# A change to a kernel

A Trainium2 kernel in raw Bass. Each change is traced through the code before it is run; then its result is given, and at the end why.

## The inputs

From the reference program:

~~~python
D_MODEL = 2048
BATCH = 1
SEQ = 256
DEPTH = 1
EPS = 1e-6
SSD_WIDTH = D_MODEL // 2
SSD_HEAD_DIM = 64
SSD_HEADS = SSD_WIDTH // SSD_HEAD_DIM
SSD_GROUPS = 2
SSD_STATE = 128
SSD_CONV = 4
SSD_CHUNK = 128
ATT_WIDTH = D_MODEL - SSD_WIDTH
ATT_HEAD_DIM = 128
ATT_HEADS = ATT_WIDTH // ATT_HEAD_DIM
ATT_KV_HEADS = 4
IDX_HEADS = 16
IDX_HEAD_DIM = 64
IDX_TOPK_MAX = 256
Q_BLOCK = 128
D_FF = 4 * D_MODEL
MIX_WIDTH = SSD_WIDTH + ATT_WIDTH
DT_COL_SCALE = 0.1
N_Z = SSD_WIDTH
N_BC = SSD_GROUPS * SSD_STATE
CONV_CH = SSD_WIDTH + 2 * N_BC
N_DT = SSD_HEADS
N_Q = ATT_HEADS * ATT_HEAD_DIM
N_KV = ATT_KV_HEADS * ATT_HEAD_DIM
N_QI = IDX_HEADS * IDX_HEAD_DIM
N_KI = IDX_HEAD_DIM
N_WI = IDX_HEADS
IN_SIZES = (N_Z, CONV_CH, N_DT, N_Q, N_KV, N_KV, N_QI, N_KI, N_WI)
IN_WIDTH = N_Z + CONV_CH + N_DT + N_Q + 2 * N_KV + N_QI + N_KI + N_WI
NSA_HEADS = 8
NSA_KV_GROUPS = 2
NSA_HPG = NSA_HEADS // NSA_KV_GROUPS
NSA_HEAD_DIM = 128
NSA_WIDTH = NSA_HEADS * NSA_HEAD_DIM
def setup_inputs(seed=0):
    out = dict(first_inputs(seed))
    for name, value in second_inputs(seed + 1).items():
        if name != "x":
            out[name + "_2"] = value
    return out
def setup_inputs(seed=0):
    import zlib
    import numpy as np
    out = dict(_drawn_inputs(seed))
    spreads = {}
    factors = {'conv_b': 6.872,
     'g_ssd': 4.369,
     'g_q': 8.0,
     'g_k': 8.0,
     'g_kidx': 4.367,
     'g_mlp': 3.142,
     'ln1_w_2': 8.0,
     'cmp_pe_k_2': 114.632,
     'cmp_pe_v_2': 145.752,
     'cmp_w1_k_2': 2.863,
     'cmp_w2_k_2': 3.009,
     'gdn_norm_w_2': 23.385,
     'ln2_w_2': 17.614,
     'ln_f_w_2': 21.956,
     'rel_table_2': 20.045}
    for name, (base, spread) in spreads.items():
        noise = np.random.default_rng([zlib.crc32(name.encode()), seed]).standard_normal(out[name].shape)
        drawn = base * np.exp(spread * noise) if base else spread * noise
        out[name] = jnp.asarray(drawn.astype(out[name].dtype))
    for name, factor in factors.items():
        out[name] = (out[name] * factor).astype(out[name].dtype)
    return out
~~~

## The kernel

This version passes the check below. Parts that the changes do not touch are left out, as marked.

~~~python
from contextlib import ExitStack
import numpy as np
import concourse.bass as bass
from concourse import mybir
F32 = mybir.dt.float32
F32R = mybir.dt.float32r
ALU = mybir.AluOpType
ACT = mybir.ActivationFunctionType
AX_X = mybir.AxisListType.X
P = 128
D = 2048
S = 256
KD = D // P
FF = 4 * D
EPS = 1e-6
NEG = -1e30
PICKED = -3e38
SSD_W, SSD_HEADS, SSD_GROUPS = 1024, 16, 2
# ... lines 19 to 21 left out
IDX_HEADS, IDX_DIM, TOPK = 16, 64, 64
Z_T, XBC_T, Q_T, K_T, QI_T = 8, 12, 8, 4, 8
NSA_HEADS, NSA_GROUPS = 8, 2
CMP_STRIDE, CMP_BLOCK, N_CMP, CMP_HID = 16, 32, 15, 256
# ... lines 26 to 29 left out
BLOCK = 512
# ... lines 31 to 34 left out
UNITS = 4
ARENA = 18128
X_AT = ARENA - KD * S
# ... lines 38 to 104 left out
MERGE_BEFORE = [("gate", 0, 3), ("gate", 0, 4), ("gate", 0, 5), ("proj", 0, 0), ("proj", 0, 1), ("proj", 0, 2),
                ("proj", 0, 3), ("proj", 0, 4), ("gate", 0, 6), ("proj", 0, 5), ("gate", 0, 7), ("proj", 0, 6),
                ("proj", 0, 7), ("gate", 1, 0), ("gate", 1, 1), ("gate", 1, 2)]
MERGE_BEHIND = [item for s in range(5) for item in (("proj", 1, s), ("gate", 1, s + 3))] + [
    ("proj", 1, s) for s in (5, 6, 7)]
# ... lines 110 to 127 stand in the diff
        out[name] = n
        n += counts[which]
# ... lines 130 to 133 left out
def rounds(n):
    for _ in range(n):
        yield
# ... lines 137 to 148 left out
def drain(*gens):
    for _ in together(*gens):
        pass
def split(ap, n):
    return ap.rearrange("p (a b) -> p a b", a=n)
def wide(ap, n):
    return ap.unsqueeze(2).to_broadcast([ap.shape[0], ap.shape[1], n])
def over(ap, n):
    return ap.unsqueeze(1).to_broadcast([ap.shape[0], n, ap.shape[1]])
def pair(buf, j):
    return buf[:, 2 * j * S:(2 * j + 2) * S]
def tile(buf, k):
    return buf[:, k * S:(k + 1) * S]
def weight_order(t):
    order, turns = [], []
    def add(name, first, n, in_turns=False):
        if in_turns:
            turns.append(len(order))
# ... lines 167 to 173 stand in the diff
                    ("w_out_att", 8), ("w_out_ssd", 8)):
        add(name, 0, n)
    mlp("w_up", "w_down")
# ... lines 177 to 216 left out
def build(nc, t_in, x_out, bias_rows, x_kept):
    with ExitStack() as ctx:
# ... lines 219 to 222 left out
        def sem(name):
            return ctx.enter_context(nc.semaphore(name))
# ... lines 225 to 231 left out
        ones = sb("ones", [P, P])
        vecs = sb("vecs", [P, sum(VECS.values())])
        eps = sb("eps", [P, 2])
        arena = sb("arena", [P, ARENA])
        psum = [ctx.enter_context(nc.psum_tensor(f"bank{i}", [P, 512], F32)) for i in range(8)]
        xT = arena[:, X_AT:ARENA]
        h_hi, h_lo, mix_hi, mix_lo = hn[:, 0, :], hn[:, 1, :], mix[:, 0, :], mix[:, 1, :]
        hn2, mix2, h2_hi, h2_lo, mix2_hi, mix2_lo = mix, hn, mix_hi, mix_lo, h_hi, h_lo
        def mat(name):
            i = MATS.index(name)
            return mats[:, i * P:(i + 1) * P]
        vec_at, at = {}, 0
# ... lines 244 to 248 left out
        def places(at, *sizes):
            out = []
            for n in sizes:
                assert at + n <= ARENA
                out.append(arena[:, at:at + n])
                at += n
            return out, at
# ... lines 256 to 269 left out
        (state_T, xdt0, xdt1, xds, b_tok, cb00, cb01, cb10, cb11, dec0, dec1, c_dec, ysq0, ysq1, gate_root), at = places(
            kept_1, 1024, 1024, 1024, 1024, 2 * P, P, P, P, P, 512, 512, 512, 512, 512, 512)
# ... lines 272 to 279 stand in the diff
        first_half_at = NSA_HEADS * S
        kv_raw = arena[:, first_half_at:first_half_at + 8 * S]
        bias3, gab3 = split(bias, NSA_HEADS), split(gab, 2)
        (w_cmp2, vsvw, sqc, sqd, root_2, conv_acc_2), shared_at = places(keep2, 4 * P, 1024, 512, 512, 512, 512)
        sq_2 = [sqc, sqd]
        blocks, _ = places(shared_at, CMP_BLOCK * 2 * N_CMP, CMP_BLOCK * 2 * N_CMP)
        (hid0, hid1, kcmpT, vcmp, pc0, pc1, cst, nst0, nst1), at = places(
            shared_at + 2 * 512 + 2 * 640, 4 * N_CMP, 4 * N_CMP, 2 * N_CMP, 2 * P, NSA_HEADS * 7, NSA_HEADS * N_CMP,
            3 * NSA_HEADS, 4, 4)
        assert at <= X_AT
        hid, p_cmp = [hid0, hid1], [pc0, pc1]
        blocks_r = [split(mix2[:, m, 8 * S:8 * S + CMP_BLOCK * 4 * N_CMP], CMP_BLOCK) for m in range(2)]
        hid_rows = [buf[0:4 * N_CMP, 0:CMP_HID] for buf in blocks]
        (np0, np1, npt0, npt1), _ = places(shared_at, 512, 512, 640, 640)
# ... lines 294 to 302 left out
        (state, conv_acc_3, d_all), at = places(0, HALF_HEADS * P, 512, 512)
        assert at <= first_half_at
        (eg,), at = places(keep2, HALF_HEADS * S)
# ... lines 306 to 314 left out
        (gdn_in1, gdn_z1), _ = places(at, 3 * HALF_HEADS * S, HALF_HEADS * S)
# ... lines 316 to 341 left out
        (x_tok0, x_tok1, ln_rows, tok_sq0, tok_sq1, tok_ss, tok_sum), _ = places(2816, D, D, D, BLOCK, BLOCK, 8, 2)
        x_tok, tok_sq = [x_tok0, x_tok1], [tok_sq0, tok_sq1]
        def block_of(c, n):
            return x_tok[c][:, BLOCK * n:BLOCK * (n + 1)]
# ... lines 346 to 352 left out
        for u, (p, _) in enumerate(unit_of):
# ... lines 354 to 360 left out
        unit_hi, unit_lo, unit_used = sem("unit_hi_made"), sem("unit_lo_made"), sem("unit_used")
        bank_read = [sem(f"gemm_bank_read{i}") for i in range(3)]
        norm_summed = sem("norm_summed")
        norm_root, norm_rstd = sem("norm_root"), sem("norm_rstd")
        norm_scaled, norm_hi, norm_lo = sem("norm_scaled"), sem("norm_hi"), sem("norm_lo")
        res_squared, res_gathered = sem("residual_squared"), sem("residual_gathered")
# ... lines 367 to 373 left out
        att_pe, att_dve, att_act = [[sem(f"att{c}_{n}") for c in range(2)] for n in ("pe", "dve", "act")]
        conv_near, conv_taps, conv_silu_done = sem("conv_near_taps"), sem("conv_far_taps"), sem("conv_silu")
        conv_halved, conv_tanh, z_tanh, gate_tanh = sem("conv_halved"), sem("conv_tanh"), sem("z_tanh"), sem("nsa_gates_tanh")
        x_back, x_saved, cmp2_loaded, grid_loaded, out_written = (
            sem("x_back"), sem("x_saved"), sem("w_cmp2_loaded"), sem("bias_grid_loaded"), sem("out_written"))
# ... lines 379 to 385 stand in the diff
        cmp_pe, cmp_dve, cmp_act = sem("compress_pe"), sem("compress_dve"), sem("compress_act")
        pc_logits, pc_exp, pc_dve = sem("compressed_logits"), sem("compressed_exp"), sem("compressed_dve")
        nsa_pe, nsa_dve, nsa_act = [[sem(f"nsa{c}_{n}") for c in range(2)] for n in ("pe", "dve", "act")]
# ... lines 389 to 391 left out
        tail_pe, tail_dve, tail_act = [[sem(f"delta_out{c}_{n}") for c in range(2)] for n in ("pe", "dve", "act")]
        delta_pe, delta_dve, delta_act = [[sem(f"delta{c}_{n}") for c in range(2)] for n in ("pe", "dve", "act")]
# ... lines 394 to 399 left out
        tok_turned, tok_copied = sem("x_turned"), sem("x_turned_copied")
        down_made, down_added = sem("down_first_tokens_made"), sem("down_added")
# ... lines 402 to 405 left out
        def bank_done(e, use):
            e.wait_ge(bank_read[use % 3], use // 3 + 1)
        block = ctx.enter_context(nc.Block())
        @block.tensor
        def _(e):
# ... lines 411 to 423 left out
            def products_moving(out, unit_at, o, n, x, at, m, first, last):
                hi, lo = w_hi[:, unit_at % UNITS, o:o + n], w_lo[:, unit_at % UNITS, o:o + n]
                e.matmul(out, x[:, 0, at:at + m], hi, start=first, stop=False)
                e.matmul(out, x[:, 0, at:at + m], lo, start=False, stop=False)
                return e.matmul(out, x[:, 1, at:at + m], hi, start=False, stop=last)
# ... lines 429 to 459 left out
            def project(tiles, x, first=0, k_tiles=KD, ready=None):
                nonlocal use
                for t in range(tiles):
                    yield from column(bank_free(), x, first, k_tiles, None if t else ready)
                    use += 1
                    yield
            def column_pair(x, ready, in_turn=1, at_four=None):
                nonlocal unit, use
                banks = []
                for _ in range(2):
                    banks.append(bank_free())
                    use += 1
                for k0 in range(0, KD, in_turn):
                    if k0 == 4 and at_four:
                        at_four()
                    for j in range(2):
                        for k in range(k0, k0 + in_turn):
                            if j == 0 and k % 2 == 0:
                                e.wait_ge(ready[0], ready[1][k])
                            n = unit + 2 * (k // UNIT_K) + j
                            if k % UNIT_K == 0:
                                e.wait_ge(unit_lo, n + 1)
                            done = products(banks[j], n, (k % UNIT_K) * P, P, x, k * S, k == 0, k == KD - 1)
                            if k % UNIT_K == UNIT_K - 1:
                                done.then_inc(unit_used, 1)
                unit += 4
            def project_tokens(width, n, x):
# ... lines 487 to 492 left out
                for k in range(KD):
                    if k % per_unit == 0:
                        e.wait_ge(unit_lo, unit + 1)
                    for c in range(2):
                        done = products_moving(banks[c][:, 0:n], unit, (k % per_unit) * width, n, x, k * S + c * P, P,
                                               k == 0, k == KD - 1)
                    if k % per_unit == per_unit - 1:
                        done.then_inc(unit_used, 1)
                        unit += 1
# ... lines 502 to 507 stand in the diff
            def gained_x(n):
                return xg_lo, [KD * n + k - k % 2 + 2 for k in range(KD)]
            def first_sums():
                yield from rounds(5)
                folded_norm(1)
# ... lines 513 to 516 left out
            drain(project(QI_T - 1, mix), first_sums())
            def head_sums():
# ... lines 519 to 522 left out
                for s in range(1, 7):
                    yield from rounds(4)
                    e.wait_ge(head_squared, s + 1)
                    e.matmul(psum[6][:, :], ones[:, :], sq_1[s % 2], start=True, stop=True).then_inc(head_summed, 1)
# ... lines 527 to 553 left out
            def turn_small(at_use, rows_n, bank):
# ... lines 555 to 559 left out
                src = dtwiT if rows_n == 33 else gabT
# ... lines 561 to 568 left out
            def attention(c):
                A = ATT
                yield from rounds(3 * c)
                for it, (qb, h0) in enumerate(att_batches[c::2]):
# ... lines 573 to 598 left out
                    for j in range(nh):
                        kv = (h0 + j) // 2
# ... lines 601 to 622 left out
                    done = e.transpose(psum[3][:, g * P:(g + 1) * P], tile(xbcT, 8 + g)[:, 0:P], mat("ident"))
# ... lines 624 to 675 left out
            def project_out_att():
                e.wait_ge(att_dve[0], 15)
                e.wait_ge(att_dve[1], 15)
                yield from project(KD, mix, 8, 8)
            drain(one_after_another(together(attention(0), attention(1)), ssd_prepare(),
                                    together(ssd_output(0), ssd_output(1)), ssd_gate()),
# ... lines 682 to 699 stand in the diff
                for half in range(2):
                    for j in range(2):
                        for c in range(2):
                            t = 4 * n + 2 * half + j
# ... lines 704 to 745 stand in the diff
            drain(project(6, mix2))
            stacked_column(hn2, normed(1))
            def compress_piece(m, n):
                nonlocal unit
# ... lines 750 to 754 left out
                for half in range(2):
                    e.wait_ge(unit_lo, unit + 1)
# ... lines 757 to 984 left out
                        e.transpose(bank_b[:, heads[j]], tile(nk_, j)[:, tok], mat("ident"))
                    for j in range(2):
                        done = e.transpose(bank_b[:, 256 + j * P:256 + (j + 1) * P], tile(nv_, j)[:, tok], mat("ident"))
# ... lines 988 to 1056 left out
        def _(e):
            unit = use = made = 0
            def split_to(n):
                nonlocal made
                while made < min(n, UNIT_AT["end"]):
                    p, half = unit_of[made]
                    i = made % UNITS
                    e.wait_ge(unit_hi, made + 1)
                    if made // 2 == UNIT_AT["gab"] // 2:
                        hi, w = split(w_hi[:, i, :], UNIT_K), ring[:, p % PIECES, half * UNIT:(half + 1) * UNIT]
                        e.tensor_tensor(hi[:, :, 64:104], split(w, UNIT_K)[:, :, 0:40], hi[:, :, 0:40].bitcast(F32),
                                        ALU.subtract).then_inc(unit_lo, 1)
                        made += 1
                        continue
                    e.tensor_tensor(w_lo[:, i, :], ring[:, p % PIECES, half * UNIT:(half + 1) * UNIT],
                                    w_hi[:, i, :].bitcast(F32), ALU.subtract).then_inc(unit_lo, 1)
                    made += 1
            def project(n_uses, per_use, evacuate=None):
                nonlocal unit, use
                for s in range(n_uses):
                    for i in range(per_use):
                        split_to(unit + UNITS)
                        unit += 1
                        if i == per_use - 1:
                            if evacuate:
                                e.wait_ge(unit_used, unit)
                                evacuate(s, psum[use % 3], bank_read[use % 3])
                            use += 1
                        yield
            def add_half(dst, bank, read):
                e.wait_ge(lifted, LIFTS[use])
                e.tensor_tensor(dst, dst, bank[:, 0:S], ALU.add).then_inc(read, 1)
# ... lines 1089 to 1092 left out
            def column_pair(dst):
                nonlocal unit, use
                split_to(unit + UNITS + 2)
                unit += 4
                for j in range(2):
                    add_half(tile(dst, j), psum[use % 3], bank_read[use % 3])
                    use += 1
# ... lines 1100 to 1367 left out
            def ssd_gate():
# ... lines 1369 to 1379 left out
                for g in range(2):
                    root = gate_root[:, g * S:(g + 1) * S]
                    e.wait_ge(gate_act, A[f"root{g}"])
                    e.reciprocal(root, root).then_inc(gate_dve, 1)
# ... lines 1384 to 1395 left out
            def project_out_att():
                e.wait_ge(x_back, 16)
                yield from project(16, 1, residual)
            drain(one_after_another(together(attention(0), attention(1)), ssd_prepare(),
# ... lines 1400 to 1452 stand in the diff
                            elif i > 5:
                                for t in range(4 * n + 2 * i - 16, 4 * n + 2 * i - 14):
                                    gained(t, "ln1", mix2)
                        if m and f == 3 and n > 0 and i == 4:
                            e.wait_ge(ln_loaded, 16)
                            e.wait_ge(tok_squared, 2 * n)
                            for c in range(2):
                                e.tensor_tensor(block_of(c, n - 1), block_of(c, n - 1),
                                                ln_rows[:, BLOCK * (n - 1):BLOCK * n], ALU.mult).then_inc(tok_gained, 1)
                    if b == 16:
                        e.wait_ge(tok_copied, 8)
                    for c in range(2):
                        if c == 0:
                            e.wait_ge(down_made, b + 1)
                        else:
                            e.wait_ge(unit_used, unit)
                        bank = psum[3 + 2 * (b % 2) + c][:, :]
                        if m == 0 and f == 0:
                            e.tensor_copy(block_of(c, n), bank).then_inc(down_added, 1)
                        else:
                            if m == 0:
# ... lines 1474 to 1488 stand in the diff
            for t in range(KD - 4, KD):
                gained(t, "ln1", mix2)
            column_pair(kv_raw)
            drain(project(6, 2, to_tiles(kv_raw[:, 2 * S:])), norm(1, "ln1", root_2[:, 0:S], h2_hi, h2_lo))
            drain(project(1, 2, to_rows(gabT, 104)))
            def compress_blocks(m):
                e.wait_ge(kv_scaled, 2 * m + 2)
                for g in range(2):
                    src = kcvc[:, (2 * m + g) * S:(2 * m + g + 1) * S].rearrange("p (m r) -> p r m", r=CMP_STRIDE)
# ... lines 1498 to 1726 left out
                    e.tensor_tensor(split(e_, 2), over(mat("ident"), 2), split(e_, 2), ALU.subtract).then_inc(delta_dve[c], 1)
# ... lines 1728 to 1831 left out
        def _(e):
            unit = use = made = 0
            def split_to(n):
                nonlocal made
                while made < min(n, UNIT_AT["end"]):
                    p, half = unit_of[made]
                    i = made % UNITS
                    if made >= 2:
                        e.wait_ge(piece_loaded[p % PIECES], 16 * (p // PIECES + 1))
                    if made >= UNITS:
                        e.wait_ge(unit_used, made - UNITS + 1)
                    e.copy(w_hi[:, i, :], ring[:, p % PIECES, half * UNIT:(half + 1) * UNIT]).then_inc(unit_hi, 1)
                    made += 1
            def lift(dst):
                e.wait_ge(unit_used, unit)
                e.copy(dst, psum[use % 3][0:dst.shape[0], S:2 * S]).then_inc(lifted, 1)
            def project(tiles, per_use, dst=None, func=None):
                nonlocal unit, use
                for t in range(tiles):
                    for i in range(per_use):
                        split_to(unit + UNITS)
                        unit += 1
                        if i == per_use - 1:
                            if dst is not None:
                                lift(tile(dst, t))
                            use += 1
                            if func and t > 0:
                                func(tile(dst, t - 1), use - 2)
                            if func and t == tiles - 1:
                                func(tile(dst, t), use - 1)
                        yield
            def column_pair(dst):
                nonlocal unit, use
                split_to(unit + UNITS + 2)
                unit += 4
                for j in range(2):
                    lift(tile(dst, j))
                    use += 1
# ... lines 1870 to 1974 left out
            def scoring():
                yield from rounds(3)
                for n in range(2 * QI_T):
# ... lines 1978 to 1981 left out
                    e.activation(split(relu_buf[n % 2], 2)[:, :, 0:nk], split(psum[3 + n % 2][:, :], 2)[:, :, 0:nk], ACT.Relu,
                                 scale=float(IDX_DIM) ** -0.5).then_inc(score_relu, 1)
# ... lines 1984 to 1996 left out
            def attention(c):
                A, V, W = ATT["act"], ATT["dve"], ATT["pe"]
                pr, pt, st = relu_buf[c], (pt0, pt1)[c], (st0, st1)[c]
                for it, (qb, h0) in enumerate(att_batches[c::2]):
# ... lines 2001 to 2007 left out
                    for j in range(nh):
                        done = e.activation(pr[:, j * nk:(j + 1) * nk], pr[:, j * nk:(j + 1) * nk], ACT.Exp,
                                            bias=st[:, j:j + 1], scale=1.0, accum_out=st[:, 4 + j:5 + j])
# ... lines 2011 to 2076 left out
            def ssd_gate():
                A, V = GATE["act"], GATE["dve"]
                for g in range(2):
                    for j in range(2):
                        e.wait_ge(gate_dve, V[f"zy{g}{j}"])
                        e.activation(ysq[g][j], pair(zT, 2 * g + j), ACT.Square).then_inc(gate_act, 1)
                    yield
                yield
                for g in range(2):
                    e.wait_ge(gate_pe, g + 1)
                    e.activation(gate_root[:, g * S:(g + 1) * S], psum[6 + g][:, 0:S], ACT.Sqrt, bias=eps[:, 0:1],
                                 scale=1.0 / (SSD_W // SSD_GROUPS)).then_inc(gate_act, 1)
                    for j in range(2):
                        e.wait_ge(gate_dve, V[f"g{g}{j}"])
                        e.copy(pair(mix_hi, 2 * g + j), pair(zT, 2 * g + j)).then_inc(gate_act, 1)
                    yield
            e.wait_ge(rows_written, 16)
            drain(one_after_another(together(attention(0), attention(1)), ssd_prepare(),
# ... lines 2095 to 2134 stand in the diff
                    e.activation(tok_sq[c], block_of(c, n), ACT.Square,
                                 accum_out=tok_ss[:, 4 * c + n:4 * c + n + 1]).then_inc(tok_squared, 1)
            def gained_pair(s):
                e.wait_ge(back_added, s + 1)
# ... lines 2139 to 2165 stand in the diff
                gained_pair(s)
            n_gathered += 1
            column_pair(kv_raw)
            drain(project(6, 2, kv_raw[:, 2 * S:]), norm(1, "ln1", root_2[:, 0:S], h2_hi))
            drain(project(1, 2, gabT))
            def gate_tanhs():
                e.wait_ge(small_copied, 3)
                e.activation(split(gates, 2), gab3[:, :, 0:24], ACT.Tanh, scale=0.5).then_inc(gate_tanh, 1)
                e.activation(split(beta, 2), gab3[:, :, 32:40], ACT.Tanh, scale=0.5).then_inc(gate_tanh, 1)
            def blocks_hi(m):
                e.wait_ge(blk_added, m + 1)
                e.copy(blocks_r[m][:, :, 0:2 * N_CMP], split(blocks[m], CMP_BLOCK)).then_inc(blk_hi, 1)
            def compress_rows(m):
                e.wait_ge(unit_used, unit)
                e.copy(hid_rows[m], psum[3][0:4 * N_CMP, 0:CMP_HID]).then_inc(cmp_act, 1)
            def compress_gelu(m):
                e.wait_ge(cmp_pe, 2 * m + CMP["pe"]["turned"])
                e.activation(hid[m], psum[4][:, 0:4 * N_CMP], ACT.Gelu_apprx_tanh).then_inc(cmp_act, 1)
# ... lines 2184 to 2424 left out
            for c in range(2):
                e.wait_ge(tok_summed, c + 1)
                e.activation(tok_sum[:, c:c + 1], tok_sum[:, c:c + 1], ACT.Sqrt, bias=eps[:, 0:1],
                             scale=1.0 / D).then_inc(tok_root, 1)
# ... lines 2429 to 2438 left out
        def _(e):
# ... lines 2440 to 2456 left out
            def near_taps(stage, dst, name, tiles, accs, t_buf, first, with_bias=None):
                nonlocal n_conv
                for i in range(12):
                    t, src, a, tmp = first + i, tile(dst, i), accs[i % 3], tile(t_buf, i % 2)
# ... lines 2461 to 2487 left out
            e.dma_start(xT, t_in["x"]).then_inc(x_back, 16)
# ... lines 2489 to 2491 left out
            e.dma_start(x_kept, xT).then_inc(x_saved, 16)
            e.wait_ge(x_saved, 16)
            normed(1, root_2[:, 0:S])
            for t in range(8):
                bank_done(e, USE["kv"] + t)
# ... lines 2497 to 2503 stand in the diff
            near_taps("gdn0", gdn_in0, "conv_w2", 24, conv_accs[1], sqc, 0)
            near_taps("gdn1", gdn_in1, "conv_w2", 24, conv_accs[2], arena[:, 1536:2048], 12)
# ... lines 2506 to 2512 left out
            e.dma_start(xT, x_kept).then_inc(x_back, 16)
# ... lines 2514 to 2517 left out
        def _(e):
            def load_x(n):
                part = slice(n * KD * S // 4, (n + 1) * KD * S // 4)
                e.dma_start(xT[:, part], t_in["x"][:, part]).then_inc(x_loaded[n], 16)
# ... lines 2522 to 2541 left out
def columns(w, k_tiles=KD):
    n = w.shape[1] // P
    return np.ascontiguousarray(w.reshape(k_tiles, P, n, P).transpose(2, 1, 0, 3)).reshape(n, P, -1)
def halves(w):
    return np.ascontiguousarray(columns(w, 8).reshape(-1, 2, P, UNIT).transpose(0, 2, 1, 3)).reshape(-1, P, PIECE)
def pieces(w, width):
    return np.ascontiguousarray(w.reshape(KD, P, width).transpose(1, 0, 2).reshape(P, -1, PIECE).transpose(1, 0, 2))
# ... lines 2549 to 2556 left out
def kernel(**inputs):
# ... lines 2558 to 2563 left out
    at, cut = 0, {}
    for name, n in (("z", 1024), ("xbc", 1536), ("dt", 16), ("q", 1024), ("k", 512), ("v", 512), ("qi", 1024),
                    ("ki", 64), ("wi", 16)):
        cut[name] = w_in[:, at:at + n]
        at += n
    at = 0
    for name, n in (("nq", 1024), ("kv", 1536), ("gate", 24), ("qkv", 3072), ("gz", 1024), ("a", 8), ("b", 8),
                    ("merge", 4096)):
        cut[name] = w_in2[:, at:at + n]
        at += n
    kv = [cut["kv"][:, 256 * i:256 * i + 256] for i in range(6)]
# ... lines 2575 to 2577 left out
    conv2 = _np.concatenate([conv2[:, 1024 * m + 512 * h:1024 * m + 512 * h + 512] for h in range(2)
                             for m in range(3)], axis=1)
    cmp1 = [row_tiles(a[n][0], CMP_BLOCK).reshape(P, -1, PIECE).transpose(1, 0, 2) for n in ("cmp_w1_k_2", "cmp_w1_v_2")]
    papb = [halves(a[n][0]) for n in ("w_pa_2", "w_pb_2")]
# ... lines 2582 to 2587 stand in the diff
        g_k=channels(a["g_k"][0]), g_ki=channels(_np.concatenate([a["g_kidx"][0], a["g_kidx"][0]])),
        conv_w=channels(a["conv_w"][0]), conv_b=channels(a["conv_b"][0]),
        d_skip=channels(_np.repeat(a["d_skip"][0], 64)), dt_bias=everywhere(a["dt_bias"][0]),
# ... lines 2591 to 2594 left out
    arrays = {
# ... lines 2596 to 2602 left out
        "w_cmp2": _np.concatenate([row_tiles(a["cmp_w2_k_2"][0], 2), row_tiles(a["cmp_w2_v_2"][0], 2)], axis=1),
        "w_qi": columns(cut["qi"]),
        "w_q": columns(cut["q"]),
        "w_k": columns(cut["k"]),
        "w_v": pieces(cut["v"], 512),
        "w_xbc": columns(cut["xbc"]),
# ... lines 2609 to 2615 stand in the diff
        "w_vsvw": pieces(_np.concatenate([kv[3], kv[5]], axis=1), 512),
        "w_cmp1": _np.concatenate(cmp1),
        "w_gdn0": columns(half[0]),
        "w_gdn1": columns(half[1]),
        "w_gz0": columns(cut["gz"][:, 0:512]),
        "w_gz1": columns(cut["gz"][:, 512:1024]),
# ... lines 2622 to 2628 stand in the diff
    nc = _bacc.Bacc("TRN2", target_bir_lowering=False, num_devices=1)
    t_in, feed = {}, {}
    for name, v in arrays.items():
        v = _np.ascontiguousarray(v)
# ... lines 2633 to 2641 left out
~~~

## The check

Each version is built for the chip and then run in the instruction-level simulator with its race detector on. The run must end, and the outputs must be finite and agree with the reference within bounds. A version can fail by a data race, a semaphore race, a deadlock, NaN or inf, wrong values, a read of memory that it has not written, or a refusal by the build. The simulator fills memory that was never written with NaN and refuses most reads of bytes that still belong to an earlier tile. The race detector takes semaphore waits and drains, with what follows from them, as order. Queue order serves between TensorE's matmuls and transposes, except in the row-tile case below; on another engine it does not order a compute instruction's write after an earlier compute instruction's read, whatever the distance. It also counts as data races, when nothing orders them, two engines on one PSUM bank and 32-partition quadrant, reads included; two matmuls from different row tiles of one tiling mode into one bank and quadrant; and two Pool instructions in which different Q7 cores both read or both write the same 16 partitions, the cores being counted from each operand's start partition. A wait on an engine's compute instruction covers its earlier compute instructions. Most reads of SBUF or PSUM bytes last written under another tensor's name are refused, padding included.

## Change 1, to the kernel above

~~~diff
--- before.py
+++ after.py
@@ -110,18 +110,17 @@
 def merge_size(items):
     return 2 * len(items), sum(4 if kind == "gate" else 2 for kind, _, _ in items)
 STAGES = dict(qi=(8, 16), kidt=(1, 2), q=(8, 16), k=(4, 8), v=(2, 8), xbc=(12, 24), z=(8, 16),
-              out_att=(16, 16), out_ssd=(16, 16), mlp=(64, 256), kv=(8, 16), gab=(1, 2), nq_vsvw=(10, 40),
+              out_att=(16, 16), out_ssd=(16, 16), mlp=(0, 256), kv=(8, 16), gab=(1, 2), nq_vsvw=(10, 40),
               gdn0=(12, 24), gz0=(4, 8), merge_early=merge_size(MERGE_EARLY), gdn1=(12, 24), gz1=(4, 8),
               merge_before=merge_size(MERGE_BEFORE), merge_behind=merge_size(MERGE_BEHIND), w_o=(16, 32),
-              mlp2=(64, 256))
+              mlp2=(0, 256))
 NORM_TURNS = (17, 17)
 FOLDED = 8
 WARM_UP = 14
 LIFTED = dict(qi=range(8), kidt=range(1), q=range(8), k=range(4), xbc=range(12), z=range(8),
-              mlp=range(64), kv=range(8), gab=range(1), nq_vsvw=range(8), gdn0=range(12),
+              kv=range(8), gab=range(1), nq_vsvw=range(8), gdn0=range(12),
               gz0=range(4), merge_early=range(2 * len(MERGE_EARLY)), gdn1=range(12), gz1=range(4),
-              merge_before=range(2 * len(MERGE_BEFORE)), merge_behind=range(2 * len(MERGE_BEHIND)),
-              mlp2=range(64))
+              merge_before=range(2 * len(MERGE_BEFORE)), merge_behind=range(2 * len(MERGE_BEHIND)))
 def starts(which):
     out, n = {}, 0
     for name, counts in STAGES.items():
@@ -167,7 +166,7 @@
         order.extend(t[name][first + i] for i in range(n))
     def mlp(up, down):
         for f in range(FF // D):
-            add(up, f * KD, KD, f == 0)
+            add(up, f * KD, KD)
             add(down, f * KD, KD)
     add("w_qi", 0, QI_T, True)
     for name, n in (("w_kidt", 1), ("w_q", Q_T), ("w_k", K_T), ("w_v", 4), ("w_xbc", XBC_T), ("w_z", Z_T),
@@ -272,8 +271,9 @@
         assert at <= X_AT - (XBC_T + Z_T) * S
         xdt, cbT, dec, ysq = [xdt0, xdt1], [[cb00, cb01], [cb10, cb11]], [dec0, dec1], [[ysq0, ysq1], [dec0, dec1]]
         att_batches = [(0, 0), (0, 4), (1, 0), (1, 2), (1, 4), (1, 6)]
-        (sqa, sqb, root_m, relu_a, relu_b, relu_c), at = places(0, 512, 512, S, 512, 512, 512)
-        sq_m, relu_m = [sqa, sqb], [relu_a, relu_b, relu_c]
+        (relu0_, relu1_, root_m), _ = places(0, 2 * BLOCK, 2 * BLOCK, 2)
+        (up_turned0, up_turned1), _ = places(10240, 4 * S, 4 * S)
+        relu_m, turned_m = [relu0_, relu1_], [up_turned0, up_turned1]
         sq_total, *sq_bufs = [arena[:, X_AT - 512 * n:X_AT - 512 * (n - 1)] for n in (1, 2, 3)]
         (bias, gdn_in0, gdn_z0, gab, gates, beta), keep2 = places(
             0, NSA_HEADS * S, 3 * HALF_HEADS * S, HALF_HEADS * S, 80, 48, 16)
@@ -379,7 +379,8 @@
         prep_pe, prep_dve, prep_act = sem("ssd_prep_pe"), sem("ssd_prep_dve"), sem("ssd_prep_act")
         out_pe, out_dve, out_act = [[sem(f"ssd_out{c}_{n}") for c in range(2)] for n in ("pe", "dve", "act")]
         gate_pe, gate_dve, gate_act = sem("ssd_gate_pe"), sem("ssd_gate_dve"), sem("ssd_gate_act")
-        up_scaled, up_squared, up_hi, up_lo = sem("up_scaled"), sem("up_squared"), sem("up_hi"), sem("up_lo")
+        up_made, up_read, up_squared, up_turned, up_hi, up_lo = (
+            sem("up_first_tokens_made"), sem("up_read"), sem("up_squared"), sem("up_turned"), sem("up_hi"), sem("up_lo"))
         xg_hi, xg_lo = sem("gained_x_hi"), sem("gained_x_lo")
         gate_sigmoid, pads_cleared = sem("nsa_gates"), sem("pads_cleared")
         blk_added, blk_hi, blk_lo = sem("blocks_added"), sem("blocks_hi"), sem("blocks_lo")
@@ -502,6 +503,11 @@
                         yield
             def normed(i):
                 return norm_lo, [8 * i + k // 2 + 1 for k in range(KD)]
+            def token_norm(i):
+                e.wait_ge(res_gathered, FOLDED * i)
+                for c in range(2):
+                    done = e.matmul(psum[7][:, c:c + 1], sq_total[:, c * P:(c + 1) * P], ones[:, 0:1], start=True, stop=True)
+                done.then_inc(norm_summed, 1)
             def folded_norm(i):
                 e.wait_ge(res_gathered, FOLDED * i)
                 e.matmul(psum[7][:, 0:S], ones[:, :], sq_total[:, 0:S], start=True, stop=True).then_inc(norm_summed, 1)
@@ -682,18 +688,17 @@
                   one_after_another(project(XBC_T + Z_T, hn), project_out_att()))
             A = GATE["dve"]
             drain(project(KD, mix, 0, 8, (gate_dve, [A[f"lo{k // 4}{k // 2 % 2}"] for k in range(8)])))
-            def turned_x():
-                for b in range(8):
-                    n, c = b // 2, b % 2
-                    yield from rounds(2)
-                    for t in range(4 * n + 1, 4 * n + 4):
+            def turned_x(b):
+                n, c = b // 2, b % 2
+                if b == 0:
+                    for t in range(KD):
                         bank_done(e, USE["w_o"] + t)
-                    if b >= 4:
-                        e.wait_ge(tok_copied, b - 3)
-                    for j in range(4):
-                        done = e.transpose(psum[3 + b % 4][:, j * P:(j + 1) * P],
-                                           tile(xT, 4 * n + j)[:, c * P:(c + 1) * P], mat("ident"))
-                    done.then_inc(tok_turned, 1)
+                if b >= 3:
+                    e.wait_ge(tok_copied, b - 2)
+                for j in range(4):
+                    done = e.transpose(psum[b % 3][:, j * P:(j + 1) * P],
+                                       tile(xT, 4 * n + j)[:, c * P:(c + 1) * P], mat("ident"))
+                done.then_inc(tok_turned, 1)
             def turned_back(n):
                 b = 3 * (D // BLOCK) + n
                 e.wait_ge(down_added, 2 * (b + 1))
@@ -704,42 +709,62 @@
                             done = e.transpose(psum[3 + 2 * (b % 2) + half][:, j * S + c * P:j * S + (c + 1) * P],
                                                x_tok[c][:, t * P:(t + 1) * P], mat("ident"))
                     done.then_inc(back_turned, 1)
+            def up_blocks(m, f, x):
+                nonlocal unit
+                for n in range(D // BLOCK):
+                    b = (4 * m + f) * (D // BLOCK) + n
+                    for k in range(KD):
+                        if m and f == 0 and n == 1 and k % 2 == 0:
+                            turned_x(k // 2)
+                        if f == 0 and n == 0:
+                            if k % 2 == 0:
+                                e.wait_ge(xg_lo, gained_x(1 + 2 * m)[1][k])
+                            if k == 12:
+                                token_norm(2 + 2 * m)
+                        if k % 2 == 0:
+                            e.wait_ge(unit_lo, unit + 1)
+                        for c in range(2):
+                            if k == 0 and n >= 2:
+                                e.wait_ge(up_read, 2 * (b - 2) + c + 1)
+                            elif k == 0 and f > 0:
+                                e.wait_ge(down_added, 2 * (b - 2) + c + 1)
+                            done = products_moving(psum[3 + 2 * (n % 2) + c][:, :], unit, (k % 2) * BLOCK, BLOCK, x,
+                                                   k * S + c * P, P, k == 0, k == KD - 1)
+                            if c == 0 and k == KD - 1:
+                                done.then_inc(up_made, 1)
+                        if k % 2:
+                            done.then_inc(unit_used, 1)
+                            unit += 1
             def down_blocks(m, f, hid):
                 nonlocal unit
                 for n in range(D // BLOCK):
                     b = (4 * m + f) * (D // BLOCK) + n
-                    if m and b < 18:
-                        e.wait_ge(tok_copied, 8)
-                    elif b >= 2:
-                        e.wait_ge(down_added, 2 * (b - 1))
                     back = m == 0 and f == 3
                     if back and n >= 2:
                         e.wait_ge(back_added, 2 * (n - 1))
                     for k in range(KD):
                         if back and n > 0 and k == 8:
                             turned_back(n - 1)
-                        if n == 0 and k % 2 == 0:
-                            e.wait_ge(up_lo, 8 * (4 * m + f) + k // 2 + 1)
+                        if n == 0 and k % 4 == 0:
+                            e.wait_ge(up_lo, b + k // 4 + 1)
                         if k % 2 == 0:
                             e.wait_ge(unit_lo, unit + 1)
                         for c in range(2):
-                            done = products_moving(psum[3 + 2 * (b % 2) + c][:, :], unit, (k % 2) * BLOCK, BLOCK, hid,
+                            if k == 0 and n >= 2:
+                                e.wait_ge(down_added, 2 * (b - 2) + c + 1)
+                            elif k == 0:
+                                e.wait_ge(up_read, 2 * (b + 2) + c + 1)
+                            done = products_moving(psum[3 + 2 * (n % 2) + c][:, :], unit, (k % 2) * BLOCK, BLOCK, hid,
                                                    k * S + c * P, P, k == 0, k == KD - 1)
                             if c == 0 and k == KD - 1:
                                 done.then_inc(down_made, 1)
                         if k % 2:
                             done.then_inc(unit_used, 1)
                             unit += 1
-            def mlp(n, x, hid):
-                ready = gained_x(1 + 2 * n)
+            def mlp(m, x, hid):
                 for f in range(FF // D):
-                    if f == 0:
-                        column_pair(x, ready)
-                        folded_norm(2 + 2 * n)
-                        drain(project(KD - 2, x), *([turned_x()] if n else []))
-                    else:
-                        drain(project(KD, x))
-                    down_blocks(n, f, hid)
+                    up_blocks(m, f, x)
+                    down_blocks(m, f, hid)
             mlp(0, hn, mix)
             column_pair(mix2, gained_x(2), at_four=lambda: turned_back(3))
             folded_norm(3)
@@ -1400,53 +1425,56 @@
                                     together(ssd_output(0), ssd_output(1)), ssd_gate()),
                   one_after_another(conv_stage(0, xbcT, zT, Z_T, "conv_w", XBC_T, 0), project_out_att()))
             drain(project(16, 1, gained_residual("g_mlp", hn)))
-            n_up = 0
-            def relu_scaled(t):
-                nonlocal n_up, use
-                buf = relu_m[n_up % 3]
-                add_half(tile(buf, t % 2), psum[use % 3], bank_read[use % 3])
-                if t % 2:
-                    bank_done(e, use - 1)
-                    bank_done(e, use)
-                    if n_up % 32 == 0:
-                        split_to(unit + UNITS)
-                        e.wait_ge(norm_root, 2 + 2 * (n_up // 32))
-                        e.reciprocal(root_m, root_m).then_inc(norm_rstd, 1)
-                        e.wait_ge(norm_rstd, 2 + 2 * (n_up // 32))
-                    e.scalar_tensor_tensor(out=split(buf, 2), in0=split(buf, 2), scalar=0.0, in1=over(root_m, 2), op0=ALU.max,
-                                           op1=ALU.mult).then_inc(up_scaled, 1)
-                    n_up += 1
-                use += 1
-            def squared_lo(n, hid):
-                e.wait_ge(up_hi, n + 1)
-                e.tensor_tensor(pair(hid[:, 1, :], n % 8), relu_m[n % 3], pair(hid[:, 0, :], n % 8).bitcast(F32),
+            def turn_up(b, i):
+                buf, out = relu_m[b % 2], turned_m[b % 2]
+                if i == 1:
+                    e.wait_ge(up_squared, 2 * (b + 1))
+                if i in (1, 2):
+                    for q in (2 * i - 2, 2 * i - 1):
+                        for r in range(4):
+                            src = buf[32 * r:32 * r + 32, :].rearrange("p (c t w) -> p c t w", c=2, t=4)
+                            dst = out[32 * q:32 * q + 32, :].rearrange("p (t c w) -> p c t w", t=4, c=2)
+                            done = e.transpose(dst[:, :, :, 32 * r:32 * r + 32], src[:, :, :, 32 * q:32 * q + 32])
+                    done.then_inc(up_turned, 1)
+            def squared_lo(b, hid):
+                e.wait_ge(up_turned, 2 * (b + 1))
+                e.wait_ge(up_hi, b + 1)
+                at = b % 4 * 4 * S
+                e.tensor_tensor(hid[:, 1, at:at + 4 * S], turned_m[b % 2], hid[:, 0, at:at + 4 * S].bitcast(F32),
                                 ALU.subtract).then_inc(up_lo, 1)
-            def up_tiles(first, hid):
+            def up_blocks(m, f, hid):
                 nonlocal unit
-                for t in range(first, KD):
-                    for i in range(2):
+                for n in range(D // BLOCK):
+                    b = (4 * m + f) * (D // BLOCK) + n
+                    for i in range(8):
                         split_to(unit + UNITS)
                         unit += 1
-                        if i == 1:
-                            relu_scaled(t)
-                            if t % 2 == 0 and t > 0:
-                                squared_lo(n_up - 1, hid)
-                            elif t == KD - 1:
-                                squared_lo(n_up - 1, hid)
-                        yield
+                        if f == 0 and n == 0 and i == 7:
+                            e.wait_ge(norm_root, 2 + 2 * m)
+                            e.reciprocal(root_m, root_m).then_inc(norm_rstd, 1)
+                        if n > 0:
+                            if i in (1, 2):
+                                turn_up(b - 1, i)
+                            elif i == 4:
+                                squared_lo(b - 1, hid)
             def back_to_x(n):
                 b = 3 * (D // BLOCK) + n
                 for half in range(2):
                     e.wait_ge(back_turned, 2 * n + half + 1)
                     e.tensor_tensor(pair(xT, 2 * n + half), pair(xT, 2 * n + half), psum[3 + 2 * (b % 2) + half][:, :],
                                     ALU.add).then_inc(back_added, 1)
-            def down_blocks(m, f):
+            def down_blocks(m, f, hid):
                 nonlocal unit
                 for n in range(D // BLOCK):
                     b = (4 * m + f) * (D // BLOCK) + n
                     for i in range(8):
                         split_to(unit + UNITS)
                         unit += 1
+                        if n == 0:
+                            if i in (1, 2):
+                                turn_up(b + 3, i)
+                            elif i == 4:
+                                squared_lo(b + 3, hid)
                         if m == 0 and f == 3 and n > 0:
                             if i == 5:
                                 back_to_x(n - 1)
@@ -1474,15 +1502,9 @@
                                 e.wait_ge(down_added, 2 * (b - 4) + c + 1)
                             e.tensor_tensor(block_of(c, n), block_of(c, n), bank, ALU.add).then_inc(down_added, 1)
             def mlp(m, hid):
-                nonlocal unit
                 for f in range(FF // D):
-                    if f == 0:
-                        split_to(unit + UNITS + 2)
-                        unit += 4
-                        relu_scaled(0)
-                        relu_scaled(1)
-                    drain(up_tiles(0 if f else 2, hid))
-                    down_blocks(m, f)
+                    up_blocks(m, f, hid)
+                    down_blocks(m, f, hid)
             mlp(0, mix)
             split_to(unit + UNITS)
             back_to_x(D // BLOCK - 1)
@@ -2095,40 +2117,47 @@
                                     together(ssd_output(0), ssd_output(1)), ssd_gate()),
                   one_after_another(conv_stage(0, xbcT, zT, Z_T), project(16, 1)))
             drain(project_gathered(1, "g_mlp", hn))
-            n_up = 0
-            def up_tile(t, hid):
-                nonlocal n_up, use
-                buf = relu_m[n_up % 3]
-                if n_up >= 3:
-                    e.wait_ge(up_lo, n_up - 2)
-                lift(tile(buf, t % 2))
-                use += 1
-                if t % 2:
-                    if n_up % 32 == 0:
-                        split_to(unit + UNITS)
-                        e.wait_ge(norm_summed, 2 + 2 * (n_up // 32))
-                        e.activation(root_m, psum[7][:, 0:S], ACT.Sqrt, bias=eps[:, 0:1], scale=1.0 / D).then_inc(norm_root, 1)
-                    e.wait_ge(up_scaled, n_up + 1)
-                    e.activation(buf, buf, ACT.Square).then_inc(up_squared, 1)
-                    e.wait_ge(up_squared, n_up + 1)
-                    e.copy(pair(hid[:, 0, :], n_up % 8), buf).then_inc(up_hi, 1)
-                    n_up += 1
-            def up_tiles(first, hid):
+            def relu_squared(b):
+                buf = relu_m[b % 2]
+                if b >= 2:
+                    e.wait_ge(up_turned, 2 * (b - 1))
+                for c in range(2):
+                    if c == 0:
+                        e.wait_ge(up_made, b + 1)
+                    else:
+                        e.wait_ge(unit_used, unit)
+                    e.activation(buf[:, c * BLOCK:(c + 1) * BLOCK], psum[3 + 2 * (b % 2) + c][:, :], ACT.Relu,
+                                 scale=root_m[:, c:c + 1]).then_inc(up_read, 1)
+                for c in range(2):
+                    part = buf[:, c * BLOCK:(c + 1) * BLOCK]
+                    e.wait_ge(up_read, 2 * b + c + 1)
+                    e.activation(part, part, ACT.Square).then_inc(up_squared, 1)
+            def squared_hi(b, hid):
+                at = b % 4 * 4 * S
+                e.wait_ge(up_turned, 2 * (b + 1))
+                e.copy(hid[:, 0, at:at + 4 * S], turned_m[b % 2]).then_inc(up_hi, 1)
+            def turned_copy(b):
+                e.wait_ge(tok_turned, b + 1)
+                e.copy(block_of(b % 2, b // 2), psum[b % 3][:, :]).then_inc(tok_copied, 1)
+            def up_blocks(m, f, hid):
                 nonlocal unit
-                for t in range(first, KD):
-                    for i in range(2):
+                for n in range(D // BLOCK):
+                    b = (4 * m + f) * (D // BLOCK) + n
+                    for i in range(8):
+                        if n > 0 and i == 0:
+                            if f == 0 and n == 1:
+                                e.wait_ge(norm_rstd, 2 + 2 * m)
+                            relu_squared(b - 1)
                         split_to(unit + UNITS)
                         unit += 1
-                        if i == 1:
-                            up_tile(t, hid)
-                        yield
-            def turned_copies():
-                yield
-                for b in range(8):
-                    n, c = b // 2, b % 2
-                    yield from rounds(2)
-                    e.wait_ge(tok_turned, b + 1)
-                    e.copy(block_of(c, n), psum[3 + b % 4][:, :]).then_inc(tok_copied, 1)
+                        if f == 0 and n == 0 and i == 7:
+                            e.wait_ge(norm_summed, 2 + 2 * m)
+                            e.activation(root_m, psum[7][:, 0:2], ACT.Sqrt, bias=eps[:, 0:1],
+                                         scale=1.0 / D).then_inc(norm_root, 1)
+                        if n > 0 and i == 3:
+                            squared_hi(b - 1, hid)
+                        if m and f == 0 and 8 * n + i in range(9, 17):
+                            turned_copy(8 * n + i - 9)
             def squares(n):
                 for c in range(2):
                     e.wait_ge(down_added, 2 * (2 * (FF // D) - 1) * (D // BLOCK) + 2 * n + c + 1)
@@ -2139,27 +2168,26 @@
                 for t in (2 * s, 2 * s + 1):
                     e.activation(tile(mix2[:, 0, :], t), tile(xT, t), ACT.Copy, scale=vec("ln1", t)).then_inc(xg_hi, 1)
                 gather(s)
-            def down_blocks(m, f):
+            def down_blocks(m, f, hid):
                 nonlocal unit
                 for n in range(D // BLOCK):
+                    b = (4 * m + f) * (D // BLOCK) + 3
                     for i in range(8):
+                        if n == 0 and i == 0:
+                            relu_squared(b)
                         split_to(unit + UNITS)
                         unit += 1
+                        if n == 0 and i == 3:
+                            squared_hi(b, hid)
                         if f == FF // D - 1 and n > 0:
                             if m and i == 1:
                                 squares(n - 1)
                             elif m == 0 and i > 5:
                                 gained_pair(2 * n + i - 8)
             def mlp(m, hid):
-                nonlocal unit
                 for f in range(FF // D):
-                    if f == 0:
-                        split_to(unit + UNITS + 2)
-                        unit += 4
-                        up_tile(0, hid)
-                        up_tile(1, hid)
-                    drain(up_tiles(0 if f else 2, hid), *([turned_copies()] if f == 0 and m else []))
-                    down_blocks(m, f)
+                    up_blocks(m, f, hid)
+                    down_blocks(m, f, hid)
             mlp(0, mix)
             split_to(unit + UNITS)
             for s in (6, 7):
@@ -2497,7 +2525,7 @@
                 e.wait_ge(norm_lo, 8 + 4 + t // 2 + 1)
                 e.tensor_tensor(arena[:, X_AT + (8 + t) * S:X_AT + (9 + t) * S], tile(kv_raw, t), root_2[:, 0:S],
                                 ALU.mult).then_inc(kv_scaled, 1)
-            e.wait_ge(up_lo, 32)
+            e.wait_ge(up_lo, 16)
             e.wait_ge(rows_written, 16)
             e.dma_start(bias3, grid).then_inc(grid_loaded, 16)
             e.dma_start(w_cmp2, t_in["w_cmp2"]).then_inc(cmp2_loaded, 16)
@@ -2582,6 +2610,8 @@
     def down_tokens(w):
         return _np.concatenate([pieces(w[D * f:D * (f + 1), BLOCK * n:BLOCK * (n + 1)], BLOCK)
                                 for f in range(FF // D) for n in range(D // BLOCK)])
+    def up_tokens(w):
+        return _np.concatenate([pieces(w[:, BLOCK * n:BLOCK * (n + 1)], BLOCK) for n in range(FF // BLOCK)])
     mats, hot = constants()
     vec_parts = dict(
         g_mix=channels(a["g_mix"][0]), g_ssd=channels(a["g_ssd"][0]), g_q=channels(a["g_q"][0]),
@@ -2609,7 +2639,7 @@
         "w_z": columns(cut["z"]),
         "w_out_ssd": halves(a["w_out"][0][0:1024]),
         "w_out_att": halves(a["w_out"][0][1024:2048]),
-        "w_up": columns(a["w_up"][0]),
+        "w_up": up_tokens(a["w_up"][0]),
         "w_down": down_tokens(a["w_down"][0]),
         "w_kv": columns(_np.concatenate([kv[0], kv[1], kv[2], kv[4]], axis=1)),
         "w_nq": columns(cut["nq"]),
@@ -2622,7 +2652,7 @@
         "w_merge": columns(cut["merge"]),
         "w_papb": _np.concatenate(papb),
         "w_o": columns(a["w_o_2"][0]),
-        "w_up2": columns(a["w_up_2"][0]),
+        "w_up2": up_tokens(a["w_up_2"][0]),
         "w_down2": down_tokens(a["w_down_2"][0]),
         "ln_f_rows": everywhere(a["ln_f_w_2"]),
     }
~~~

### Trace

1. The diff, hunk by hunk.
- STAGES/LIFTED: `mlp`, `mlp2` become `(0, 256)`, no lifts; uses of banks 0-2 drop by 64 each.
- `weight_order`: up weights are no longer laid out in turns.
- Arena: `relu_m` two of 1024 at 0, `root_m` [P, 2] at 2048, `turned_m` two of 1024 at 10240.
- Semaphores: `up_made`, `up_read`, `up_turned` new; `up_scaled` gone.
- PE: `token_norm` (bank 7), `turned_x` on banks 0-2, `up_blocks` on banks 3-6, new bank waits in `down_blocks`.
- DVE: `turn_up` (32x32 transposes), `squared_lo`, reciprocal of `root_m`.
- ACT: `relu_squared`, `squared_hi`, `turned_copy`, square root into `root_m`.
- Pool: `up_lo` wait 32 becomes 16.
- Host: `up_tokens` for `w_up`, `w_up2`.

2. Weights and unit counts. One unit is 8 k-tiles of 128 columns, so 1024 columns, and a piece is two units. `pieces(w, 512)` holds 16*512 = 8192 columns per block, 4 pieces, 8 units. `up_tokens` gives 16 blocks, 64 pieces, so `add(up, f * KD, KD)` takes 16 pieces, four blocks. Units: 4*4*8 = 128 up plus 128 down = 256. `(k % 2) * BLOCK` picks the right half unit. Without `column_pair` in `mlp` the straight order is the right one. This closes.

3. Norm per token. `e.matmul(psum[7][:, c:c + 1], sq_total[:, c * P:(c + 1) * P], ones[:, 0:1], ...)` gives, for each token on its partition, the sum over channels. The second `start=True` clears only written bits; the first column's data stays, as the Trainium skill's "PSUM — Partial Sum Buffer" says of `first_mm`. ACT waits `norm_summed` 2 (m=0) or 4 (m=1), DVE waits `norm_root`, ACT waits `norm_rstd` before the first Relu. Could PE wait at k=12 for ACT while ACT waits for PE? ACT at i=7 splits to base+11, whose last split needs unit_used base+7; PE passes unit 6 just after `token_norm`, whose `res_gathered` gathers stand before `up_blocks`. No cycle.

4. PSUM banks. Up b=0 writes banks 3 and 4, b=1 banks 5 and 6, b=2 waits `up_read` 1 and 2, the Relus of b=0. Down n=0, f=0 (b=0): waits `2 * (b + 2) + c + 1` = 5, 6, the Relus of up block 2, same banks. Down n=2: `down_added` 1, 2, down block 0. Up f=1, n=0 (b=4): `down_added` 5, 6, down block 2. Last trip, f=3 of m=1, down n=3 (b=31): `down_added` 59, 60, block 29. ACT reads c=0 after `up_made` b+1 while PE writes the c=1 bank; c=1 waits `unit_used` for the whole block. Ordered throughout.

5. Buffers on ACT and DVE. Relu into `relu_m[b % 2]` for b=2 waits `up_turned` 2, both groups of block 0. Square waits `up_read`. Is `turned_m[0]` rewritten at b=2 while DVE's own `squared_lo(0)` still reads? Queue order does not serve there. Before `squared_lo(1)` DVE waits `up_hi` 2; that ACT copy waited `up_turned` 4, an increment of DVE instructions issued after `squared_lo(0)`, so the read is covered. ACT's read of block 0 is covered by `up_hi` 1.

6. The layout of the turned block. `buf` is written at `c * BLOCK` with 512 channels: column c*512 + t*128 + w, partition = token within half c. `hid` is read by `products_moving` at `k * S + c * P`: column t*256 + c*128 + token, partition = channel. The turn must therefore send block (c, t) of `buf` to (t, c) of `out`.
The source is `rearrange("p (c t w) -> p c t w", c=2, t=4)`, sliced to [32, 2, 4, 32], walked c outer, t inner. The destination's rearrange, of `p (t c w)`, is read here as giving `p t c w`, sliced to [32, 4, 2, 32], walked t outer, c inner. Do the two walks meet?
Trip r=0, q=0, 32x32 blocks in stream order:
- source 0 (c0,t0) at column 0 goes to destination (t0,c0) at column 0. Right.
- source 1 (c0,t1) at column 128 goes to (t0,c1) at column 128. It belongs at 256.
- source 2 (c0,t2), column 256, goes to (t1,c0), column 256. It belongs at 512.
- source 3 (c0,t3), column 384, goes to (t1,c1), column 384.
- source 4 (c1,t0), column 512, goes to (t2,c0), column 512. It belongs at 128.
- source 7 (c1,t3) goes to (t3,c1), column 896. Right.
On that reading the destination view is in memory order, so the walk is a plain ascending one: the [c][t] order is kept instead of exchanged. Middle trip r=1, q=2 differs only in partitions and the offset inside each 128, and is the same permutation. Six of eight 128-column tiles are misplaced in every block, in both MLPs.

7. Consequence. For k=0, c=1 the down product reads channel tile 1 of the first token half and multiplies it by weights for channel tile 0 while adding into the second half's tokens. Both `squared_hi` and `squared_lo` copy `turned_m` straight across with the same column order, so nothing undoes it. The weights `w_down` keep their order. All columns are written (eight distinct places), so values are finite. Whether the builder compares the middle dims of a DVE transpose is not shown; the Trainium skill does not say. Element counts agree.

8. Token copies in m=1. `turned_x(b)` stands at even k of block n=1, banks b%3, from b=3 on waiting `tok_copied` b-2, the copy of b-3. ACT's `turned_copy(j)` stands at 8n+i = 9+j. `turned_x(7)` needs `tok_copied` 5, copy 4 at i=5, whose split needs only six units of the block used, reached before k=12. No cycle. DVE waits `tok_copied` 8 at b=16 before it adds.

9. Other places. Arena: `turned_m` ends at 12288; the squares begin at X_AT-1536 = 12496; the token buffers end at 9994. `root_m` at 2048 lies under `kv_raw`, but ACT waited `up_read` 32 for its last reads before lifting there. Pool's `up_lo` 16 equals sixteen blocks of MLP one, and covers DVE's reads of `relu_m`. `up_lo` in down n=0, k=12 is b+4, block 3, which DVE issues at i=4 needing only `unit_used` base+4. All closed.

10. Weighing. Synchronisation, banks and space hold in the printed lines. The fault is the `dst` rearrange in `turn_up`, certain on every schedule: the hidden activations reach the down projection with tiles and token halves mixed, finite but wrong. A refusal over the middle dims is the lesser possibility. Forecast: wrong values.

Verdict before the run: it gives wrong values (chance of passing: 6 in 100).

### Result

The version passed the check. It also gave the right result on a Trainium2 chip.

## Why change 1 passed

A near version deadlocked:

~~~text
DeadlockException: Deadlock detected!
simulate(): machine quiescent with 26 timeline(s) still parked — deadlock:
  core 0 I-16948: parked on SemWait { wait: SyncWait { sync_type: semaphore, id: 113, ant_name: Some("unit_hi_made"), wait_mode: sem_ge_imm, wait_value: Some(420), wait_reg: None }, receive_overhead_ns: 7 }
  core 0 I-21629: parked on SemWait { wait: SyncWait { sync_type: semaphore, id: 188, ant_name: Some("compress_pe"), wait_mode: sem_ge_imm, wait_value: Some(2), wait_reg: None }, receive_overhead_ns: 8 }
[cut]
~~~

From that version to this one:

~~~diff
--- before.py
+++ after.py
@@ -2526,5 +2526,5 @@
                 e.tensor_tensor(arena[:, X_AT + (8 + t) * S:X_AT + (9 + t) * S], tile(kv_raw, t), root_2[:, 0:S],
                                 ALU.mult).then_inc(kv_scaled, 1)
-            e.wait_ge(up_lo, 32)
+            e.wait_ge(up_lo, 16)
             e.wait_ge(rows_written, 16)
             e.dma_start(bias3, grid).then_inc(grid_loaded, 16)
~~~

In the kernel before the change each MLP raised `up_lo` once per pair of tiles, 8 per `f`, so 32 meant the end of the first MLP. Now `squared_lo` raises it once per block: 4 blocks times 4 rounds is 16. `e.wait_ge(up_lo, 16)` therefore still marks that end.

The wait protects the bytes under `bias`, which lies on both `relu_m` buffers (columns 0 to 2047). `squared_lo` for block 15 follows the transposes that read `relu_m`, so 16 covers them.

The near version kept 32, a count only the second MLP completes. Pool then never issues the `w_cmp2` and `bias3` loads, nor the taps behind them, while the second MLP stands behind that work. The message shows waits on `compress_pe` at 2 and `unit_hi_made` at 420. Neither is Pool's own wait; likely both are downstream of it. The deciding rule, increments per round against the waited constant, comes from the code.

The other risk was `turn_up`, whose buffers hold the middle dims as `c t` and `t c`, while its views list both as `c t`. The correct result in simulator and on chip implies that block (c, t) reaches (t, c). That reading is inferred.

The trace in hindsight. Step 6 went wrong. It took the destination's rearrange for `p (t c w) -> p t c w`, where `turn_up` has `p (t c w) -> p c t w`. The sliced shapes are both [32, 2, 4, 32], walked c outer, t inner. Two such walks, meeting in stream order, send block (c, t) to (t, c), which removes the finding. Step 7 left open only whether the builder compares the middle dims, and step 10 called the fault "certain on every schedule". The passing version has no such fault.

Step 4's "Ordered throughout" was too wide: for `f == 0` and n below 2, `up_blocks` has no bank wait of its own, and no step visited that entry. Step 8's "six units" is five: at i=5 the last split is base+8, which needs `unit_used` base+5. Step 9 correctly closed the decisive place, `up_lo` 16.

To carry over. When a change regroups the work behind a semaphore, recount the increments per round and check every constant waited on by other engines. For a transpose between multi-dimensional views, establish how its middle dims pair before calling a layout wrong.
